# A change to a kernel

A Trainium2 kernel in Tile. Each change is traced through the code before it is run; then its result is given, and at the end why.

## The inputs

From the reference program:

~~~python
D_MODEL = 1024
BATCH = 1
SEQ = 2048
DEPTH = 1
D_MIX = D_MODEL
DN_WIDTH = D_MIX // 2
DN_HEADS = 4
DN_HEAD_DIM = DN_WIDTH // DN_HEADS
CONV_K = 4
DN_CHUNK = 64
SGU_WIDTH = D_MIX - DN_WIDTH
SGU_GROUPS = 4
SGU_GROUP_DIM = SGU_WIDTH // SGU_GROUPS
SGU_CHUNK = 128
IN_COLS = 4 * DN_WIDTH + 2 * DN_HEADS + 2 * SGU_WIDTH
MOE_GROUPS = 8
EXPERTS_PER_GROUP = 8
N_EXPERTS = MOE_GROUPS * EXPERTS_PER_GROUP
TOP_K = 2
D_EXPERT = D_MODEL // 2
MOE_BLOCK = 128
DEEPNORM_ALPHA = (2.0 * DEPTH) ** 0.25
DEEPNORM_BETA = (8.0 * DEPTH) ** -0.25
LN_EPS = 1e-5
RMS_EPS = 1e-6
kernel_name = "hybrid_deltanet_sgu_hmoe_deepnorm"
_first_inputs = setup_inputs
_narrow_inputs = setup_inputs
~~~

The reference program's inputs, by name, type and shape:

~~~text
x: float32 [1, 2048, 1024]
w_in: float32 [1, 1024, 3080]
conv_w: float32 [1, 4, 1536]
a_log: float32 [1, 4]
dt_bias: float32 [1, 4]
dn_norm_w: float32 [1, 128]
sgu_ln_g: float32 [1, 512]
sgu_ln_b: float32 [1, 512]
w_spatial: float32 [1, 4, 128, 128]
b_spatial: float32 [1, 4, 128]
w_out: float32 [1, 1024, 1024]
ln1_g: float32 [1, 1024]
ln1_b: float32 [1, 1024]
w_router_group: float32 [1, 1024, 8]
b_router_group: float32 [1, 8]
w_router_expert: float32 [1, 1024, 64]
b_router_expert: float32 [1, 64]
w_gate: float32 [1, 64, 1024, 512]
w_up: float32 [1, 64, 1024, 512]
w_down: float32 [1, 64, 512, 1024]
ln2_g: float32 [1, 1024]
ln2_b: float32 [1, 1024]
~~~

## The kernel

This version passes the check below. Parts that the changes do not touch are left out, as marked.

~~~python
import math
from contextlib import ExitStack
import numpy as np
import concourse.bass as bass
import concourse.tile as tile
from concourse import mybir
from concourse.masks import make_identity
F32 = mybir.dt.float32
FR = mybir.dt.float32r
BF = mybir.dt.bfloat16
I32 = mybir.dt.int32
U32 = mybir.dt.uint32
AF = mybir.ActivationFunctionType
OP = mybir.AluOpType
AX = mybir.AxisListType
PSUM = bass.MemoryType.PSUM
P = 128
D = 1024
S = 2048
NT = S // P
CH = 512
NCH = S // CH
TPC = CH // P
H = 4
KD = D // P
NE = 64
DE = 512
ALPHA = 2.0 ** 0.25
LN_EPS = 1e-5
RMS_EPS = 1e-6
ORDER = [g * 8 + j for j in range(8) for g in range(8)]
SENT = 4096
def bc(ap, shape):
    return ap.to_broadcast(shape)
def chain(*gens):
    for g in gens:
        yield from g
class Threads:
    def __init__(self):
        self.t = 0.0
        self.side = []
    def add(self, gen, prio, delay=0):
        s = [prio, self.t + delay, gen, True]
        self.side.append(s)
        self.side.sort(key=lambda x: x[0])
        return s
    def step(self, s):
        r = next(s[2], None)
        if r is None:
            s[3] = False
            self.side.remove(s)
            return
        pe, lat = r
        self.t = max(self.t, s[1]) + pe
        s[1] = self.t + lat
    def ready(self):
        for s in self.side:
            if s[1] <= self.t:
                return s
        return None
    def main(self, gen):
        for pe in gen:
            self.t += pe
            s = self.ready()
            n = 0
            while s is not None and n < 2:
                self.step(s)
                n += 1
                s = self.ready()
    def finish(self, *streams):
        self.until(lambda: not any(s[3] for s in (streams or self.side)))
    def until(self, cond):
        while not cond():
            s = self.ready()
            if s is None:
                s = min(self.side, key=lambda x: x[1])
            self.step(s)
class K:
    def __init__(self, tc, ins, out, scr):
        self.tc, self.nc, self.i, self.out, self.scr = tc, tc.nc, ins, out, scr
    def split(self, hi, lo, src):
        nc = self.nc
        nc.scalar.activation(hi, src, AF.Copy)
        nc.vector.tensor_tensor(lo, src, hi.bitcast(F32), OP.subtract)
    def mm3(self, out, xh, xl, wh, wl, start, stop):
        nc = self.nc
        nc.tensor.matmul(out, xh, wh, start=start, stop=False)
        nc.tensor.matmul(out, xh, wl, start=False, stop=False)
        nc.tensor.matmul(out, xl, wh, start=False, stop=stop)
    def consts(self, pool):
        nc = self.nc
        self.ident = pool.tile([P, P], F32, name="ident")
        make_identity(nc, self.ident)
        self.half = pool.tile([P, 16], F32, name="half")
        nc.vector.memset(self.half, -0.5)
    def rpow(self, out, in_, w):
        self.nc.gpsimd.tensor_tensor(out, in_, self.half[:, :w], OP.pow)
    def mixer(self, base, keep, moe_load):
        tc, nc, I = self.tc, self.nc, self.i
        ident = self.ident
        hb = [P, H, P]
        CB = 16
        NB = P // CB
        W = TPC * H
        sh = [P, TPC, H]
        WP = 1040
        right = ExitStack()
        left = ExitStack()
        def pool(ctx, name, bufs, side, space=None):
            kw = {"space": space} if space is not None else {}
            return ctx.enter_context(tc.tile_pool(name=name, bufs=bufs, side=side, reuse_waits="tile", **kw))
# ... lines 112 to 121 left out
        def prefill():
            if prefills:
                dst, src = prefills.pop()
                nc.sync.dma_start(dst.rearrange("p (a b) -> p a b", b=512), src)
        def mask(m):
            return bc(m.unsqueeze(1), hb)
        def rows(v):
            return bc(v.unsqueeze(2), hb)
        class Feed:
            def __init__(f, wp, pieces, parts, depth=2, ahead=2, width=WP):
                f.parts, f.width = parts, width
                f.wp, f.src, f.raw, f.out, f.depth, f.ahead = wp, list(pieces), [], [], depth, ahead
                f.next_load = f.next_split = f.next_get = 0
                f.limit = len(f.src)
            def load(f):
                while f.next_load < len(f.src) and f.next_load < f.next_split + f.depth:
                    ap, n, width, dst = f.src[f.next_load]
                    r = f.wp.tile([P, f.width], F32, tag="raw", bufs=f.depth, name="wr")
                    rv = r[:, :n * width].rearrange("p (k n) -> p k n", k=n)
                    nc.sync.dma_start(rv, ap)
                    f.raw.append(rv)
                    f.next_load += 1
            def split(f):
                ap, n, width, dst = f.src[f.next_split]
                if dst is None:
                    hi = f.wp.tile([P, f.width], FR, tag="hi", bufs=f.parts, name="whi")[:, :n * width].rearrange("p (k n) -> p k n", k=n)
                    lo = f.wp.tile([P, f.width], FR, tag="lo", bufs=f.parts, name="wlo")[:, :n * width].rearrange("p (k n) -> p k n", k=n)
                else:
                    hi, lo = dst()
                f.load()
                self.split(hi, lo, f.raw.pop(0))
                f.out.append((hi, lo))
                f.next_split += 1
                f.load()
            def get(f):
                f.next_get += 1
                while f.next_split < min(f.limit, f.next_get + f.ahead):
                    f.split()
                return f.out.pop(0)
        GV = [(0, 4), (4, 4)]
        def xtile():
            return (xp.tile([P, 2, CH], FR, tag="xh", name="xh"), xp.tile([P, 2, CH], FR, tag="xl", name="xl"))
        def pieces(c):
            xq = [(I["xT"][c, :, 2 * q:2 * q + 2, :], 2, CH, xtile) for q in range(4)]
            wv = [(I["w_v"][0, :, k:k + n, :], n, 260, None) for k, n in GV]
            pcs = [xq[0], wv[0], xq[1], xq[2], wv[1], xq[3]]
            pcs += [(I["w_v"][1, :, k:k + n, :], n, 260, None) for k, n in GV]
            pcs += [(I["w_q"][16 + h], KD, P, None) for h in range(H)]
            pcs += [(I["w_q"][m], KD, P, None) for m in range(16)]
            return pcs
        feed = Feed(wp, [p for c in range(NCH) for p in pieces(c)], 3)
# ... lines 173 to 175 left out
        ones = cp.tile([P, P], F32, name="ones")
        nc.vector.memset(ones, 1.0)
        tri = cp.tile([P, P], F32, name="tri")
        nc.gpsimd.affine_select(tri, ones, pattern=[[1, P]], compare_op=OP.is_ge, fill=0.0,
                                base=0, channel_multiplier=-1)
        gts = cp.tile([P, P], F32, name="gts")
        nc.gpsimd.affine_select(gts, ones, pattern=[[-1, P]], compare_op=OP.is_gt, fill=0.0,
                                base=0, channel_multiplier=1)
        convw = cp.tile([P, 12, 4], F32, name="convw")
        nc.sync.dma_start(convw, I["conv_w"])
        alog = cp.tile([P, H], F32, name="alog")
        nc.sync.dma_start(alog, I["a_log"].partition_broadcast(P))
        dtb = cp.tile([P, H], F32, name="dtb")
        nc.sync.dma_start(dtb, I["dt_b"].partition_broadcast(P))
        sgg = cp.tile([P, H], F32, name="sgg")
        nc.sync.dma_start(sgg, I["sgu_g"])
        sgb = cp.tile([P, H], F32, name="sgb")
        nc.sync.dma_start(sgb, I["sgu_b"])
        dnw = cp.tile([P, 1], F32, name="dnw")
        nc.sync.dma_start(dnw, I["dn_w"])
        wsT = cp.tile(hb, F32, name="wsT")
        nc.sync.dma_start(wsT, I["w_sp"])
        cst = cp.tile(hb, F32, name="cst")
        nc.sync.dma_start(cst.rearrange("p g t -> p (g t)"), I["b_sp"].partition_broadcast(P))
        zero = cp.tile([P, 512], F32, name="zero")
        fill = cp.tile([P, 512], I32, name="fill")
        blk = {P: ones}
        bm = {}
        id16 = cp.tile([P, CB, CB], F32, name="id16")
        hpos = cp.tile([P, 16], F32, name="hpos")
        carry = cp.tile([P, 12, 3], F32, name="carry")
        St = [sp.tile(hb, F32, name=f"S{z}", bufs=1) for z in range(2)]
        def setup():
# ... lines 209 to 215 left out
            for b in (16, 32, 64):
                t = cp.tile([P, P], F32, name=f"blk{b}")
# ... lines 218 to 224 left out
            for b in (16, 32, 64):
                t = cp.tile([P, P], F32, name=f"bm{b}")
# ... lines 227 to 232 left out
        def setup_cst():
            pr = psd.tile([P, 512], F32, tag="dn", name="prs")
            nc.tensor.matmul(pr, ones, wsT.rearrange("p g t -> p (g t)"), start=True, stop=True)
            for g in range(H):
                nc.vector.scalar_tensor_tensor(cst[:, g, :], pr[:, g * P:(g + 1) * P], sgb[:, g:g + 1], cst[:, g, :],
                                               OP.mult, OP.add)
# ... lines 239 to 246 left out
        def four(lhsT, rhs, name):
            p = psd.tile(hb, F32, tag="dn", name=name)
            for h in range(H):
                nc.tensor.matmul(p[:, h, :], lhsT(h), rhs(h), start=True, stop=True)
            return p
        def tfour(src, name):
            p = psd.tile(hb, F32, tag="dn", name=name)
            for h in range(H):
                nc.tensor.transpose(p[:, h, :], src(h), ident)
            return p
        def sumsq(pt, out4):
            sq = tp.tile(hb, F32, tag="ta", bufs=5, name="sq")
            nc.scalar.activation(sq, pt, AF.Square)
            nc.vector.tensor_reduce(out4, sq, AX.X, OP.add)
        class O:
            pass
        def xsl(t, k, s):
            return t[k // 2][:, k % 2, s]
        def xpiece(o, q):
            while len(o.xh) <= q:
                h, l = o.feed.get()
                o.xh.append(h), o.xl.append(l)
        def tokmajor(o, width, fin):
            ps = [psb.tile([P, 512], F32, tag="big", name="pz") for _ in range(TPC)]
# ... lines 271 to 281 left out
        def chmajor(o, fin, last=False):
# ... lines 283 to 286 left out
            ps = psb.tile([P, 512], F32, tag="big", name="pm")
# ... lines 288 to 294 left out
        def conv(o, m, out):
            def fin(ps):
                pj = bp.tile([P, CH + 3], F32, tag="pj", name="pj")
                nc.gpsimd.tensor_copy(pj[:, :3], carry[:, m, :])
                nc.scalar.activation(pj[:, 3:], ps, AF.Copy)
                nc.scalar.activation(out, ps, AF.Copy, scale=convw[:, m, 3:4])
                nc.gpsimd.tensor_copy(carry[:, m, :], pj[:, CH:])
                for j in range(3):
                    nc.vector.scalar_tensor_tensor(out, pj[:, j:j + CH], convw[:, m, j:j + 1], out, OP.mult, OP.add)
                o.late = lambda: nc.scalar.activation(out, out, AF.Silu)
            return chmajor(o, fin)
        def start(c):
            o = O()
            o.c = c
            o.xh, o.xl, o.late, o.feed = [], [], None, feed
            feed.limit = (c + 1) * 28
            return o
        def main_a(o, prev, side, done):
            if prev is not None:
                done(prev.vp)
            o.ba = sp.tile([P, TPC, 8], F32, tag="ba", name="ba", bufs=1)
            o.vg = [bp.tile([P, 512], F32, tag="kv", name="vg", bufs=5) for _ in range(TPC)]
            def fin0(t, ps):
                nc.vector.tensor_copy(o.ba[:, t, :], ps[:, :8])
                nc.scalar.activation(o.vg[t][:, :252], ps[:, 8:260], AF.Gelu_apprx_tanh)
            def fin1(t, ps):
                nc.scalar.activation(o.vg[t][:, 252:], ps[:, :260], AF.Gelu_apprx_tanh)
            def finu(h):
                return lambda ps: nc.scalar.activation(o.uT[:, h, :], ps, AF.Gelu_apprx_tanh)
# ... lines 324 to 330 left out
            o.uT = bp.tile([P, H, CH], F32, tag="G", name="uT", bufs=1)
# ... lines 332 to 336 left out
        def main_b(o, prev, side, done):
# ... lines 338 to 340 left out
            for h in range(H):
# ... lines 342 to 344 left out
                ks.append(bp.tile([P, CH], F32, tag="kv", name="kT", bufs=5))
# ... lines 346 to 350 left out
            for h in range(H):
# ... lines 352 to 354 left out
                v = bp.tile([P, CH], F32, tag="kv", name="vT", bufs=5)
# ... lines 356 to 359 left out
            o.qT = [fp.tile([P, CH], F32, tag="qT", name="qT") for _ in range(H)]
# ... lines 361 to 366 left out
            o.zT = fp.tile([P, H, CH], F32, tag="zT", name="zT", bufs=1)
            def finz(h):
                def f(ps):
                    nc.scalar.activation(o.zT[:, h, :], ps, AF.Silu)
                    nc.vector.tensor_scalar(o.zT[:, h, :], o.zT[:, h, :], dnw, None, op0=OP.mult)
                return f
# ... lines 373 to 375 left out
        def gate_norm(o):
            o.mv, o.rs = [], []
            for t in range(TPC):
                mv = sp.tile([P, H, 2], F32, tag="mv", bufs=4, name="mv")
                for g in range(H):
                    st = sp.tile([P, 6], F32, tag="st", name="st")
                    nc.vector.bn_stats(st, o.vg[t][:, g * P:(g + 1) * P])
                    nc.vector.bn_aggr(mv[:, g, :], st)
                rs = sp.tile([P, H], F32, tag="rs", bufs=4, name="rs")
# ... lines 385 to 394 left out
        def gating(o):
            for t in range(TPC):
                pm = four(lambda g: o.vg[t][:, g * P:(g + 1) * P], lambda g: wsT[:, g, :], "pmx")
                yt = tp.tile(hb, F32, tag="ta", bufs=5, name="yts")
                for g in range(H):
                    nc.vector.scalar_tensor_tensor(yt[:, g, :], pm[:, g, :], sgg[:, g:g + 1], cst[:, g, :], OP.mult, OP.add)
                nc.vector.tensor_tensor(yt, yt, o.uT[:, :, t * P:(t + 1) * P], OP.mult)
                yield 870, 3000
                nc.sync.dma_start(self.scr["yT"][o.c, :, 4:8, t * P:(t + 1) * P], yt)
        def gates(o):
            ba = o.ba
            g3 = sp.tile(sh, F32, tag="g3", name="g3", bufs=1)
            ab = sp.tile(sh, F32, tag="gab", name="gab", bufs=1)
            mx = sp.tile(sh, F32, tag="gmx", name="gmx", bufs=1)
            be = sp.tile(sh, F32, tag="be", name="be", bufs=1)
            bsq = o.bsq = sp.tile(sh, F32, tag="bsq", name="bsq", bufs=1)
# ... lines 411 to 423 left out
            pg = psd.tile([P, 512], F32, tag="dn", name="pg")
# ... lines 425 to 427 left out
            o.eg = sp.tile([P, 3, TPC, H], F32, tag="eg", name="eg")
# ... lines 429 to 431 left out
            for t in range(TPC):
                gm = tp.tile(hb, F32, tag="ta", bufs=5, name="gm")
# ... lines 434 to 436 left out
            for t in range(TPC):
                pd = psd.tile([P, 512], F32, tag="dn", name="pd")
                nc.tensor.matmul(pd, gts, gms[t].rearrange("p h i -> p (h i)"), start=True, stop=True)
                d = fp.tile(hb, F32, tag="dec", name="dec")
# ... lines 441 to 445 left out
        def blocks(d):
            return d.rearrange("w b r s -> (b r) w s")
        def after(s):
            while s[3]:
                yield 0, 500
        def ktrans(o, ks):
            o.kt = [fp.tile(hb, F32, tag="kt", name="kt") for _ in range(TPC)]
            rk = o.rk = sp.tile(sh, F32, tag="rk", name="rk", bufs=1)
            for t in range(TPC):
                pt = tfour(lambda h: ks[h][:, t * P:(t + 1) * P], "ptk")
                nc.scalar.activation(o.kt[t], pt, AF.Copy)
                sumsq(pt, rk[:, t, :])
                yield 440, 500
        def kprep(o):
            o.ktT = []
            G = o.G = bp.tile([P, TPC, H, P], F32, tag="G", name="G", bufs=1)
            Gc = sp.tile([P, W, CB], F32, tag="Gc", name="Gc", bufs=1)
# ... lines 463 to 472 left out
            for t in range(TPC):
                p2 = tfour(lambda h: o.kt[t][:, h, :], "p2")
                kT = fp.tile(hb, F32, tag="ktT", name="ktT")
# ... lines 476 to 478 left out
            for t in range(TPC):
# ... lines 480 to 482 left out
                gd = tp.tile(hb, F32, tag="ta", bufs=5, name="gd")
# ... lines 484 to 488 left out
            L = sp.tile([P, CB, CB], F32, tag="L", name="L", bufs=1)
            nc.sync.dma_start(L, self.scr["blk"][0].rearrange("w b r s -> (w b) r s"))
            o.L = L
        def merge(o):
            yield 0, 5000
            Tt = sp.tile([P, CB, CB], F32, tag="Tt", name="Tt", bufs=1)
            nc.vector.tensor_copy(Tt, id16)
            pr = sp.tile([P, CB, CB], F32, tag="pr", name="pr", bufs=1)
# ... lines 497 to 500 left out
            Ti = sp.tile([P, CB, CB], F32, tag="Ti", name="Ti", bufs=1)
# ... lines 502 to 507 left out
            for z in range(2):
                d = sp.tile([P, W, CB], F32, tag=f"xy{z}", name=f"xy{z}", bufs=1)
# ... lines 510 to 513 left out
            def expand(t):
                XY = []
                for z in range(2):
                    m = bp.tile(hb, F32, tag="XY"[z], name="XY"[z])
                    for h in range(H):
                        nc.vector.tensor_tensor(m[:, h, :].rearrange("p (b s) -> p b s", s=CB),
                                                bc(XYc[z][:, t * H + h, :].unsqueeze(1), [P, NB, CB]),
                                                blk[CB].rearrange("p (b s) -> p b s", s=CB), OP.mult)
                    XY.append(m)
                return XY
            def bmask(t, b):
                B = bp.tile(hb, F32, tag="B", name="B")
                nc.gpsimd.tensor_tensor(B, o.G[:, t], mask(bm[b]), OP.mult)
                return B
            def q(B, X):
                p1 = four(lambda h: B[:, h, :], lambda h: X[:, h, :], "pq")
                Q = bp.tile(hb, F32, tag="Q", name="Q")
                nc.scalar.activation(Q, p1, AF.Copy)
                return Q
            def xq(X, Y, Q):
                p2 = four(lambda h: Y[:, h, :], lambda h: Q[:, h, :], "pxq")
                nc.vector.tensor_tensor(X, X, p2, OP.subtract)
            def tr(X, Y):
                p3 = tfour(lambda h: X[:, h, :], "py")
                nc.scalar.activation(Y, p3, AF.Copy)
            for t in range(0, TPC, 2):
                u = (t, t + 1)
                XY = [expand(v) for v in u]
                B = [bmask(v, 16) for v in u]
                yield 0, 3000
                for b in (16, 32, 64):
                    Q = []
# ... lines 546 to 548 left out
                    if b < 64:
                        B = [bmask(v, 2 * b) for v in u]
# ... lines 551 to 557 left out
                for z in range(2):
                    T = fp.tile(hb, F32, tag="T", name="T")
                    nc.gpsimd.tensor_tensor(T, XY[z][0], o.dec[t + z], OP.mult)
                    o.T[t + z] = T
        def vprep(o, vs):
            o.vb = []
            for t in range(TPC):
                pt = tfour(lambda h: vs[h][:, t * P:(t + 1) * P], "ptv")
                v = fp.tile(hb, F32, tag="vb", name="vb")
                nc.vector.tensor_tensor(v, pt, rows(o.bsq[:, t, :]), OP.mult)
                o.vb.append(v)
                yield 440, 0
        def qprep(o):
            o.rq = rq = sp.tile([P, TPC, H], F32, tag="rq", name="rq")
            for t in range(TPC):
                pt = tfour(lambda h: o.qT[h][:, t * P:(t + 1) * P], "ptq")
                sumsq(pt, rq[:, t, :])
                yield 440, 0
            rqf = rq.rearrange("p t h -> p (t h)")
            nc.vector.tensor_scalar(rqf, rqf, RMS_EPS, float(P), op0=OP.add, op1=OP.mult)
            self.rpow(rqf, rqf, W)
            o.rq2 = sp.tile([P, TPC, H], F32, tag="rq2", name="rq2")
            nc.vector.tensor_tensor(o.rq2, rq, rq, OP.mult)
        def attn(o):
            o.at = []
            for t in range(TPC):
                tsl = slice(t * P, (t + 1) * P)
                pa = four(lambda h: o.ktT[t][:, h, :], lambda h: o.qT[h][:, tsl], "pa")
                nc.vector.tensor_tensor(o.dec[t], pa, o.dec[t], OP.mult)
                o.at.append(o.dec[t])
                yield 870, 0
        def scan(o):
            o.outs = []
            SL = 3500
            def out(t, y, ro):
                nc.vector.tensor_tensor(ro, ro, o.rq[:, t, :], OP.mult)
                nc.vector.tensor_tensor(y, y, rows(ro), OP.mult)
                yield 0, 6000
                py = tfour(lambda h: y[:, h, :], "pyt")
                yt = tp.tile(hb, F32, tag="ta", bufs=5, name="ytd")
                nc.vector.tensor_tensor(yt, py, o.zT[:, :, t * P:(t + 1) * P], OP.mult)
                yield 440, 3000
                nc.sync.dma_start(self.scr["yT"][o.c, :, 0:4, t * P:(t + 1) * P], yt)
            for t in range(TPC):
                tsl = slice(t * P, (t + 1) * P)
                S0, S1 = St[t % 2], St[(t + 1) % 2]
                pp = four(lambda h: o.ktT[t][:, h, :], lambda h: S0[:, h, :], "pp")
                R = tp.tile(hb, F32, tag="R", bufs=1, name="R")
                nc.vector.tensor_tensor(R, pp, rows(o.eg[:, 0, t, :]), OP.mult)
                nc.vector.tensor_tensor(R, o.vb[t], R, OP.subtract)
                po = four(lambda h: o.qT[h][:, tsl], lambda h: S0[:, h, :], "po")
                nc.gpsimd.tensor_tensor(o.kt[t], o.kt[t], rows(o.eg[:, 1, t, :]), OP.mult)
                yield 1740, SL
                y = tp.tile(hb, F32, tag="o", name="o")
                nc.vector.tensor_tensor(y, po, rows(o.eg[:, 0, t, :]), OP.mult)
                pv = four(lambda h: o.T[t][:, h, :], lambda h: R[:, h, :], "pv")
                V = tp.tile(hb, F32, tag="V", bufs=1, name="V")
                nc.scalar.activation(V, pv, AF.Copy)
                yield 870, SL
                pS = four(lambda h: o.kt[t][:, h, :], lambda h: V[:, h, :], "pS")
                for h in range(H):
                    nc.vector.scalar_tensor_tensor(S1[:, h, :], S0[:, h, :], o.eg[:, 2, t, h:h + 1], pS[:, h, :],
                                                   OP.mult, OP.add)
                p4 = four(lambda h: o.at[t][:, h, :], lambda h: V[:, h, :], "p4")
                nc.vector.tensor_tensor(y, y, p4, OP.add)
                ro = sp.tile([P, H], F32, tag="ro", name="ro")
# ... lines 624 to 626 left out
                self.rpow(ro, ro, H)
                o.outs.append(run.add(out(t, y, ro), 1, 5000))
                yield 1740, SL
        run = Threads()
        o = start(0)
        setup()
        prev = None
        for c in range(NCH):
            if prev is not None:
                prev.sc = run.add(chain(after(prev.mrg), after(prev.qp), attn(prev), scan(prev)), 0)
            run.main(main_a(o, prev, run.add, run.finish))
            run.main(main_b(o, prev, run.add, run.finish))
            prev, o = o, (start(c + 1) if c + 1 < NCH else None)
        run.finish(prev.mrg, prev.qp)
        run.finish()
        while prefills:
            prefill()
        left.close()
        cp2 = pool(base, "o_c", 1, "left")
        yp = pool(base, "o_y", 4, "left")
        wp2 = pool(base, "o_w", 2, "left")
        bp2 = pool(base, "o_b", 2, "left")
        sp2 = pool(base, "o_s", 1, "left")
        g1 = cp2.tile([P, D], F32, name="g1")
        nc.sync.dma_start(g1, I["ln1_g"].partition_broadcast(P))
        b1 = cp2.tile([P, D], F32, name="b1")
        nc.sync.dma_start(b1, I["ln1_b"].partition_broadcast(P))
        wr = cp2.tile([P, KD, 72], F32, name="wr")
        nc.sync.dma_start(wr, I["w_r"])
        br = cp2.tile([P, 72], F32, name="br")
        nc.sync.dma_start(br, I["b_r"].partition_broadcast(P))
        io64 = cp2.tile([P, NE], F32, name="io64")
        nc.gpsimd.iota(io64, pattern=[[1, NE]], base=0, channel_multiplier=0, allow_small_or_imprecise_dtypes=True)
        tok = cp2.tile([P, NT], I32, name="tok")
        nc.gpsimd.iota(tok, pattern=[[P, NT]], base=0, channel_multiplier=1)
        tokm = cp2.tile([P, NT], F32, name="tokm")
        nc.gpsimd.iota(tokm, pattern=[[P, NT]], base=-SENT, channel_multiplier=1, allow_small_or_imprecise_dtypes=True)
        onesb = cp2.tile([P, P], BF, name="onesb")
        nc.vector.memset(onesb, 1.0)
        lts = cp2.tile([P, P], BF, name="lts")
        nc.gpsimd.affine_select(lts, onesb, pattern=[[1, P]], compare_op=OP.is_gt, fill=0.0,
                                base=0, channel_multiplier=-1)
        eacc = cp2.tile([P, NE], BF, name="eacc")
        nc.vector.memset(eacc, 0.0)
        scat = []
        def ytile(kp, n):
            return lambda: (yp.tile([P, 2, CH], FR, tag="yh", name="yh").rearrange("p a (b n) -> p (a b) n", n=n),
                            yp.tile([P, 2, CH], FR, tag="yl", name="yl").rearrange("p a (b n) -> p (a b) n", n=n))
        units = [(c, 0, TPC) for c in range(NCH - 1)] + [(NCH - 1, t, 2) for t in range(0, TPC, 2)]
        pcs = []
        for c, t0, nt in units:
            kp = 1024 // (nt * P)
            ysl = slice(t0 * P, (t0 + nt) * P)
            y = [(self.scr["yT"][c, :, k:k + kp, ysl], kp, nt * P, ytile(kp, nt * P)) for k in range(0, KD, kp)]
            if nt == TPC:
                w = [(I["w_out"][:, k:k + 2, z * 512:(z + 1) * 512], 2, 512, None) for z in range(2) for k in range(0, KD, 2)]
                pcs += [p for pr in zip(y, w) for p in pr] + w[4:]
            else:
                w = [(I["w_out"][:, k:k + 1, :], 1, D, None) for k in range(KD)]
                pcs += [y[0]] + w[:kp] + [y[1]] + w[kp:]
        feed = Feed(wp2, pcs, 3, width=1024)
        loads = []
        def main_c(o, side):
            c, t0, nt = o.unit
            kp, halves = 1024 // (nt * P), 1 if nt == TPC else 2
            o.xr, o.ln, o.done, yy = [], 0, 0, []
            o.st = sp2.tile([P, TPC, 2, 6], F32, tag="st", name="st2")
            def residual(t):
                if o.before is not None:
                    run.until(lambda: o.before.done > t or o.before.done == len(o.before.xr))
                tt = c * TPC + t0 + t
                o.xr.append(bp2.tile([P, D], F32, tag="xr", bufs=4, name="xr"))
                nc.sync.dma_start(o.xr[t], I["x"][tt * P:(tt + 1) * P, :])
            for z in range(0, 2, halves):
                ps = [[psb.tile([P, 512], F32, tag="big", name="po2") for _ in range(halves)] for _ in range(nt)]
                for k in range(KD):
                    if z == 0 and k % kp == 0:
                        yy.append(feed.get())
                    if halves == 2 or k % 2 == 0:
                        hi, lo = feed.get()
                    if z == 0 and 0 <= k - 4 < nt:
                        residual(k - 4)
                    for t in range(nt):
                        ts = slice(t * P, (t + 1) * P)
                        yh, yl = (v[:, k % kp, ts] for v in yy[k // kp])
                        for h in range(halves):
                            ws = (slice(None), 0, slice(h * 512, (h + 1) * 512)) if halves == 2 else (slice(None), k % 2)
                            self.mm3(ps[t][h], yh, yl, hi[ws], lo[ws], k == 0, k == KD - 1)
                        yield 650 * halves
                    if z == 1 and k < nt:
                        nc.vector.bn_stats(o.st[:, k, 0, :], o.xr[k][:, :512])
                    if loads:
                        loads.pop(0)()
                for t in range(nt):
                    for h in range(halves):
                        zz = slice((z + h) * 512, (z + h + 1) * 512)
                        nc.vector.scalar_tensor_tensor(o.xr[t][:, zz], o.xr[t][:, zz], ALPHA, ps[t][h], OP.mult, OP.add)
            side(norm(o), 1)
            bc = side(logits(o), 2, 14000)
            o.rt = side(chain(after(bc), *([after(o.before.rt)] if o.before is not None else []), route(o)), 3)
        def norm(o):
            c, t0, nt = o.unit
            mv = sp2.tile([P, TPC, 2], F32, tag="mv", name="mv2")
            rs = sp2.tile([P, 2, TPC], F32, tag="rs", name="rs2")
            for t in range(nt):
                for z in range(2):
                    if z == 1 or nt < TPC:
                        nc.vector.bn_stats(o.st[:, t, z, :], o.xr[t][:, z * 512:(z + 1) * 512])
                nc.vector.bn_aggr(mv[:, t, :], o.st[:, t])
            nc.vector.tensor_scalar(rs[:, 0, :nt], mv[:, :nt, 1], LN_EPS, None, op0=OP.add)
            self.rpow(rs[:, 0, :nt], rs[:, 0, :nt], nt)
            yield 0, 1000
            nc.vector.scalar_tensor_tensor(rs[:, 1, :nt], mv[:, :nt, 0], -1.0, rs[:, 0, :nt], OP.mult, OP.mult)
            for t in range(nt + 1):
                if t < nt:
                    nc.scalar.activation(o.xr[t], o.xr[t], AF.Identity, bias=rs[:, 1, t:t + 1], scale=rs[:, 0, t:t + 1])
                if t > 0:
                    xr = o.xr[t - 1]
                    nc.vector.tensor_tensor(xr, xr, g1, OP.mult)
                    (nc.gpsimd if t % 2 else nc.vector).tensor_tensor(xr, xr, b1, OP.add)
                    o.ln = t
                yield 0, 700
        def logits(o):
            c, t0, nt = o.unit
            t0 += c * TPC
            o.pl = psd.tile([P, TPC, 72], F32, tag="dn", name="pl")
            for t, xr in enumerate(o.xr):
                while o.ln <= t:
                    yield 0, 500
                hT = bp2.tile([P, KD, P], F32, tag="hT", name="hT")
                for z in range(2):
                    pt = tfour(lambda k: xr[:, (4 * z + k) * P:(4 * z + k + 1) * P], "pt")
                    nc.scalar.activation(hT[:, 4 * z:4 * z + 4, :], pt, AF.Copy)
                yield 880, 2500
                nc.sync.dma_start(self.scr["h"][(t0 + t) * P:(t0 + t + 1) * P, :], xr)
                o.done = t + 1
                for k in range(KD):
                    nc.tensor.matmul(o.pl[:, t, :], hT[:, k, :], wr[:, k, :], start=k == 0, stop=k == KD - 1)
                yield 1000, 0
        def route(o):
            c, t0, nt = o.unit
            lg = sp2.tile([P, TPC, 72], F32, tag="lg", name="lg")[:, :nt]
            nc.vector.tensor_tensor(lg, o.pl[:, :nt], bc(br.unsqueeze(1), [P, nt, 72]), OP.add)
            yield from self.route(c * TPC + t0, lg, sp2, psd, io64, tok, tokm, onesb, lts, eacc, scat)
        prev.sc = run.add(chain(attn(prev), scan(prev)), 0)
        before = None
        for u, unit in enumerate(units):
            o = O()
            o.unit, o.before = unit, before
            if u == 2:
                run.finish(prev.sc)
                run.finish(*prev.outs)
                right.close()
                moe_load()
                keep["ring"] = {i: [] for i in range(2)}
                loads = [lambda i=i, k=k: keep["ring"][i].append(self.load1(i, k)) for i in range(2) for k in range(12)]
            run.main(main_c(o, run.add))
            before = o
        while loads:
            loads.pop(0)()
        run.finish()
        pc = psd.tile([P, NE], F32, tag="dn", name="pc")
        nc.tensor.matmul(pc, onesb, eacc, start=True, stop=True)
# ... lines 790 to 792 left out
    def route(self, t0, lg, sp, psd, io64, tok, tokm, onesb, lts, eacc, scat):
        tc, nc = self.tc, self.nc
        T = lg.shape[1]
        def s3(n, tag, dt=F32):
            return sp.tile([P, TPC, n], dt, tag=tag, name=tag)[:, :T]
# ... lines 798 to 801 left out
        gf = s3(1, "gf")
        nc.vector.tensor_copy(gf, gi[:, :, 0:1])
        oh = s3(8, "oh")
        nc.vector.tensor_tensor(oh, bc(io64[:, 0:8].unsqueeze(1), [P, T, 8]), bc(gf, [P, T, 8]), OP.is_equal)
        ex = s3(8, "ex")
        nc.vector.tensor_tensor(ex, lg[:, :, 0:8], bc(gm[:, :, 0:1], [P, T, 8]), OP.subtract)
        nc.scalar.activation(ex, ex, AF.Exp)
        wm = s3(64, "wm")
        for t in range(T):
            nc.vector.tensor_tensor(wm[:, t, :].rearrange("p (g e) -> p g e", g=8),
                                    lg[:, t, 8:72].rearrange("p (g e) -> p g e", g=8),
                                    bc(oh[:, t, :].unsqueeze(2), [P, 8, 8]), OP.mult)
        yield 0, 1000
        wi = s3(8, "wi")
# ... lines 816 to 820 left out
        ee = s3(2, "ee")
        nc.vector.tensor_copy(ee, ei[:, :, 0:2])
        nc.vector.scalar_tensor_tensor(ee, bc(gf, [P, T, 2]), 8.0, ee, OP.mult, OP.add)
        d = s3(1, "d")
        nc.vector.tensor_tensor(d, em[:, :, 1:2], em[:, :, 0:1], OP.subtract)
        nc.scalar.activation(d, d, AF.Exp)
        E1, E2, EB = s3(64, "E1"), s3(64, "E2"), s3(64, "EB", BF)
        ib = bc(io64.unsqueeze(1), [P, T, NE])
        nc.vector.tensor_tensor(E1, ib, bc(ee[:, :, 0:1], [P, T, NE]), OP.is_equal)
        nc.vector.tensor_tensor(E2, ib, bc(ee[:, :, 1:2], [P, T, NE]), OP.is_equal)
        nc.vector.tensor_tensor(EB, E1, E2, OP.add)
        yield 0, 22000
        pp = psd.tile([P, T, NE], F32, tag="dn", name="pp2")
# ... lines 834 to 843 left out
        w2 = s3(2, "w2")
# ... lines 845 to 849 left out
        rec = sp.tile([P, TPC, 2, 4], I32, tag="rec", bufs=2, name="rec")[:, :T]
        nc.vector.tensor_copy(rec[:, :, :, 0], bc(tok[:, t0:t0 + T].unsqueeze(2), [P, T, 2]))
        nc.vector.tensor_copy(rec[:, :, :, 1].bitcast(F32), w2)
        yield 500, 0
# ... lines 854 to 858 left out
        row = sp.tile([P, TPC, 2], I32, tag="row", bufs=2, name="row")[:, :T]
# ... lines 860 to 862 left out
        nc.vector.tensor_scalar(key, po, float(P), float(NE), op0=OP.is_ge, op1=OP.mult)
# ... lines 864 to 866 left out
        tt = slice(t0, t0 + T)
        nc.vector.scalar_tensor_tensor(rec[:, :, :, 2], cf[:, :, ::-1], float(S), bc(tokm[:, tt].unsqueeze(2), [P, T, 2]), OP.mult, OP.add)
        nc.vector.tensor_scalar(rec[:, :, :, 2], rec[:, :, :, 2], SENT, None, op0=OP.add)
        nc.vector.tensor_tensor(key, cf[:, :, ::-1], bc(tokm[:, tt].unsqueeze(2), [P, T, 2]), OP.mult)
        nc.vector.tensor_scalar(rec[:, :, :, 3], key, float(SENT), None, op0=OP.add)
        for t in range(T):
            for j in range(2):
# ... lines 874 to 878 left out
                for other in scat:
                    tc.declare_no_dep(ins, other, reason="a row of the table belongs to one expert and one position")
                scat.append(ins)
    def phase3(self, ctx, keep):
        tc, nc, I = self.tc, self.nc, self.i
        cp = ctx.enter_context(tc.tile_pool(name="p3c", bufs=1))
        wp = ctx.enter_context(tc.tile_pool(name="p3w", bufs=3))
        tp = ctx.enter_context(tc.tile_pool(name="p3t", bufs=2))
        sp = ctx.enter_context(tc.tile_pool(name="p3s", bufs=4))
        ps_g = ctx.enter_context(tc.tile_pool(name="p3pg", bufs=4, space=PSUM))
        ps_d = ctx.enter_context(tc.tile_pool(name="p3pd", bufs=2, space=PSUM))
        ps_t = ctx.enter_context(tc.tile_pool(name="p3pt", bufs=2, space=PSUM))
        ident = self.ident
        slots, nb = keep["slots"], keep["nb"]
        NX = 3
        NL = 33
        NU = 6
        g2 = cp.tile([P, D], F32, name="g2")
        nc.sync.dma_start(g2, I["ln2_g"].partition_broadcast(P))
        b2 = cp.tile([P, D], F32, name="b2")
        nc.sync.dma_start(b2, I["ln2_b"].partition_broadcast(P))
        XG = [cp.tile([P, D], F32, name=f"XG{z}") for z in range(NX)]
# ... lines 901 to 904 left out
        def ioff(ap):
            return bass.IndirectOffsetOnAxis(ap=ap.bitcast(U32), axis=0)
        def gather(xg, idx):
            nc.gpsimd.indirect_dma_start(out=xg, out_offset=None, in_=self.scr["h"], in_offset=ioff(idx[:, 0:1]),
                                         bounds_check=S - 1, oob_is_err=False)
        scatters, gathers = [], []
        def order_free(ins, i, others, every):
            for j, other in others:
                if every or (i - j) % 8:
                    tc.declare_no_dep(ins, other, reason="other rows")
        def start_f(i, xg, idx):
            f = tp.tile([P, D], F32, tag="f", name="f", bufs=3)
            nc.scalar.activation(f, xg, AF.Copy, scale=ALPHA)
            if i is None or i >= 8:
                ins = nc.gpsimd.indirect_dma_start(out=f, out_offset=None, in_=sums, in_offset=ioff(idx[:, 3:4]),
                                                   bounds_check=S - 1, oob_is_err=False)
                if i is not None:
                    ins = getattr(ins, "ins", ins)
                    order_free(ins, i, scatters, False)
                    gathers.append((i, ins))
            return f
        def transp(xg):
            a = tp.tile([P, KD, P], FR, tag="xh", name="exh")
            b = tp.tile([P, KD, P], FR, tag="xl", name="exl")
            for z in range(2):
                pt = ps_t.tile([P, 4, P], F32, tag="tr", name="ept")
                for k in range(4):
                    nc.tensor.transpose(pt[:, k, :], xg[:, (4 * z + k) * P:(4 * z + k + 1) * P], ident)
                zs = slice(4 * z, 4 * z + 4)
                self.split(a[:, zs, :], b[:, zs, :], pt)
            return a, b
        def gate_up(x, ws, mid=None):
            xh, xl = x
            pg = ps_g.tile([P, DE], F32, tag="gu", name="pg3")
            pu = ps_g.tile([P, DE], F32, tag="gu", name="pu3")
            for k in range(KD):
                hi = wp.tile([P, D], FR, tag="hi", name="ehi")
                lo = wp.tile([P, D], FR, tag="lo", name="elo")
                self.split(hi, lo, ws[k])
                self.mm3(pg, xh[:, k, :], xl[:, k, :], hi[:, :DE], lo[:, :DE], k == 0, k == KD - 1)
                self.mm3(pu, xh[:, k, :], xl[:, k, :], hi[:, DE:], lo[:, DE:], k == 0, k == KD - 1)
                if k == 2 and mid is not None:
                    mid()
            sg = tp.tile([P, DE], F32, tag="sg", name="sg")
# ... lines 949 to 951 left out
        def down(sg, ws):
            pt = ps_t.tile([P, 4, P], F32, tag="tr", name="hpt")
            for k in range(4):
                nc.tensor.transpose(pt[:, k, :], sg[:, k * P:(k + 1) * P], ident)
            hT = tp.tile([P, 4, P], F32, tag="hT", name="hT3")
            nc.scalar.activation(hT, pt, AF.Copy)
            pd = [ps_d.tile([P, 512], F32, tag="dn", name="epd") for _ in range(2)]
            for k in range(4):
                for z in range(2):
                    nc.tensor.matmul(pd[z], hT[:, k, :], ws[8 + k][:, z * 512:(z + 1) * 512], start=k == 0, stop=k == 3)
            return pd
        def finish(i, pd, f, idx):
            w = idx[:, 1:2].bitcast(F32)
            st = sp.tile([P, 2, 6], F32, tag="st", name="st3")
# ... lines 966 to 969 left out
            mv = sp.tile([P, 2], F32, tag="mv", name="mv3")
            nc.vector.bn_aggr(mv, st)
            rs = sp.tile([P, 2], F32, tag="rs", name="rs3")
# ... lines 973 to 975 left out
            o = tp.tile([P, D], F32, tag="o", name="o3")
# ... lines 977 to 979 left out
            last = sp.tile([P, 1], I32, tag="last", name="last")
# ... lines 981 to 989 left out
        FI = AF.Copy
        ov = cp.tile([P, NE], F32, name="ov")
        cum = [cp.tile([P, NE], F32, name=f"cum{z}") for z in range(2)]
# ... lines 993 to 1001 left out
        nov = cp.tile([P, 1], I32, name="nov")
        nc.vector.tensor_copy(nov, src[:, NE - 1:NE])
        el = cp.tile([P, NL + 1], F32, name="el")
        bl = cp.tile([P, NL + 1], F32, name="bl")
        li = cp.tile([P, NL + 1], F32, name="li")
        nc.gpsimd.iota(li, pattern=[[1, NL + 1]], base=0, channel_multiplier=0, allow_small_or_imprecise_dtypes=True)
        for z in range(0, NL + 1, 16):
            n = min(16, NL + 1 - z)
            t = tp.tile([P, D], F32, tag="o", name="o3").rearrange("p (l e) -> p l e", e=NE)[:, :n]
# ... lines 1011 to 1016 left out
        pt64 = cp.tile([P, 1], F32, name="pt64")
        nc.gpsimd.iota(pt64, pattern=[[0, 1]], base=P * NE, channel_multiplier=NE, allow_small_or_imprecise_dtypes=True)
        nc.vector.scalar_tensor_tensor(bl, bl, float(P * NE), bc(pt64, [P, NL + 1]), OP.mult, OP.add)
        lists = [cp.tile([P, NL + 1, 13], I32, name=f"lists{z}") for z in range(2)]
        wrow = cp.tile([P, 12], F32, name="wrow")
# ... lines 1022 to 1027 left out
        tix = cp.tile([P, 2 * NU + 1, 4], I32, name="tix")
        nc.vector.memset(tix, SENT)
        def table(ix, ls):
            nc.gpsimd.indirect_dma_start(out=ix, out_offset=None, in_=self.scr["tab"], in_offset=ioff(ls[:, 12:13]),
                                         bounds_check=S * NE - 1, oob_is_err=False)
        we = I["w_e"].rearrange("e p k n -> (e p k) n")
        def load(i):
            if i < NE:
                return self.load(i)
            ws = []
            for k in range(12):
                r = self.rp.tile([P, D], F32, tag="raw", name="er")
                nc.gpsimd.indirect_dma_start(out=r, out_offset=None, in_=we, in_offset=ioff(lists[0][:, i - NE, k:k + 1]),
                                             bounds_check=NE * P * 12 - 1, oob_is_err=False)
                ws.append(r)
            return ws
        def sl(i):
            return slots[:, order[i], :] if i < NE else tix[:, i - NE, :]
        def run(lo, hi, wss):
            fs, ws = {}, dict(wss)
            def start(i):
                fs[i] = start_f(i if i < NE else None, XG[i % NX], sl(i))
# ... lines 1050 to 1056 left out
            def mid(i):
                if pend is not None:
                    finish(*pend)
                if i not in fs:
                    start(i)
# ... lines 1062 to 1090 left out
    def run(self):
        tc = self.tc
        with ExitStack() as ctx:
            cp = ctx.enter_context(tc.tile_pool(name="base", bufs=1, side="left"))
            self.consts(cp)
            keep = {"nb": cp.tile([P, NE], I32, name="nb"), "slots": cp.tile([P, NE, 4], I32, name="slots")}
# ... lines 1097 to 1103 left out
    def ring(self, ctx):
        self.rp = ctx.enter_context(self.tc.tile_pool(name="p3r", bufs=25, side="right", reuse_waits="tile"))
    def load1(self, i, k):
        r = self.rp.tile([P, D], F32, tag="raw", name="er")
        self.nc.sync.dma_start(r, self.i["w_e"][ORDER[i], :, k, :])
        return r
    def load(self, i):
        return [self.load1(i, k) for k in range(12)]
# ... lines 1112 to 1137 left out
_IN_ORDER = ["x", "xT", "w_q", "w_v", "conv_w", "w_sp", "b_sp", "sgu_g", "sgu_b", "dn_w", "a_log", "dt_b", "w_out",
             "ln1_g", "ln1_b", "ln2_g", "ln2_b", "w_r", "b_r", "w_e"]
def kernel(**inputs):
# ... lines 1141 to 1144 left out
    ins = {k: nc.dram_tensor("in_" + k, v.shape, F32, kind="ExternalInput").ap() for k, v in arrays.items()}
    out = nc.dram_tensor("out_0", (2 * S, D), F32, kind="ExternalOutput").ap()
# ... lines 1147 to 1155 left out
~~~

## The check

Each version is built for the chip and then run in the instruction-level simulator with its race detector on. The run must end, and the outputs must be finite and agree with the reference within bounds. A version can fail by a data race, a semaphore race, a deadlock, NaN or inf, wrong values, a read of memory that it has not written, or a refusal by the build. The simulator fills memory that was never written with NaN and refuses most reads of bytes that still belong to an earlier tile. Tile gives a tile its slot at its first write; tiles of one tag take their slots in the order in which the code first writes them, while other ready work may be reordered; a deadlock over slots is found when the kernel is built. The race detector takes semaphore waits and drains, with what follows from them, as order. Queue order serves between TensorE's matmuls and transposes, except in the row-tile case below; on another engine it does not order a compute instruction's write after an earlier compute instruction's read, whatever the distance. It also counts as data races, when nothing orders them, two engines on one PSUM bank and 32-partition quadrant, reads included; two matmuls from different row tiles of one tiling mode into one bank and quadrant; and two Pool instructions in which different Q7 cores both read or both write the same 16 partitions, the cores being counted from each operand's start partition. A wait on an engine's compute instruction covers its earlier compute instructions. Most reads of SBUF or PSUM bytes last written under another tensor's name are refused, padding included.

## Change 1, to the kernel above

~~~diff
--- before.py
+++ after.py
@@ -684,7 +684,7 @@
             else:
                 w = [(I["w_out"][:, k:k + 1, :], 1, D, None) for k in range(KD)]
                 pcs += [y[0]] + w[:kp] + [y[1]] + w[kp:]
-        feed = Feed(wp2, pcs, 3, width=1024)
+        feed = Feed(wp2, pcs, 2, ahead=1, width=1024)
         loads = []
         def main_c(o, side):
             c, t0, nt = o.unit
@@ -693,9 +693,9 @@
             o.st = sp2.tile([P, TPC, 2, 6], F32, tag="st", name="st2")
             def residual(t):
                 if o.before is not None:
-                    run.until(lambda: o.before.done > t or o.before.done == len(o.before.xr))
+                    run.until(lambda: o.before.done > t - 2 or o.before.done == len(o.before.xr))
                 tt = c * TPC + t0 + t
-                o.xr.append(bp2.tile([P, D], F32, tag="xr", bufs=4, name="xr"))
+                o.xr.append(bp2.tile([P, D], F32, tag="xr", bufs=6, name="xr"))
                 nc.sync.dma_start(o.xr[t], I["x"][tt * P:(tt + 1) * P, :])
             for z in range(0, 2, halves):
                 ps = [[psb.tile([P, 512], F32, tag="big", name="po2") for _ in range(halves)] for _ in range(nt)]
@@ -704,8 +704,12 @@
                         yy.append(feed.get())
                     if halves == 2 or k % 2 == 0:
                         hi, lo = feed.get()
-                    if z == 0 and 0 <= k - 4 < nt:
-                        residual(k - 4)
+                    if z == 0 and k < nt:
+                        if k < 2:
+                            residual(k)
+                    if z == 0 and k >= KD - 2:
+                        for t in range(k - KD + 4, nt, 2):
+                            residual(t)
                     for t in range(nt):
                         ts = slice(t * P, (t + 1) * P)
                         yh, yl = (v[:, k % kp, ts] for v in yy[k // kp])
@@ -722,7 +726,7 @@
                         zz = slice((z + h) * 512, (z + h + 1) * 512)
                         nc.vector.scalar_tensor_tensor(o.xr[t][:, zz], o.xr[t][:, zz], ALPHA, ps[t][h], OP.mult, OP.add)
             side(norm(o), 1)
-            bc = side(logits(o), 2, 14000)
+            bc = side(logits(o), 2, 19000)
             o.rt = side(chain(after(bc), *([after(o.before.rt)] if o.before is not None else []), route(o)), 3)
         def norm(o):
             c, t0, nt = o.unit
@@ -799,12 +803,14 @@
         for t in range(T):
             nc.vector.max(gm[:, t, :], lg[:, t, 0:8])
             nc.vector.max_index(gi[:, t, :], gm[:, t, :], lg[:, t, 0:8])
+        yield 0, 500
         gf = s3(1, "gf")
         nc.vector.tensor_copy(gf, gi[:, :, 0:1])
         oh = s3(8, "oh")
         nc.vector.tensor_tensor(oh, bc(io64[:, 0:8].unsqueeze(1), [P, T, 8]), bc(gf, [P, T, 8]), OP.is_equal)
         ex = s3(8, "ex")
         nc.vector.tensor_tensor(ex, lg[:, :, 0:8], bc(gm[:, :, 0:1], [P, T, 8]), OP.subtract)
+        yield 0, 500
         nc.scalar.activation(ex, ex, AF.Exp)
         wm = s3(64, "wm")
         for t in range(T):
@@ -818,12 +824,14 @@
         for t in range(T):
             nc.vector.max(em[:, t, :], wi[:, t, :])
             nc.vector.max_index(ei[:, t, :], em[:, t, :], wi[:, t, :])
+        yield 0, 500
         ee = s3(2, "ee")
         nc.vector.tensor_copy(ee, ei[:, :, 0:2])
         nc.vector.scalar_tensor_tensor(ee, bc(gf, [P, T, 2]), 8.0, ee, OP.mult, OP.add)
         d = s3(1, "d")
         nc.vector.tensor_tensor(d, em[:, :, 1:2], em[:, :, 0:1], OP.subtract)
         nc.scalar.activation(d, d, AF.Exp)
+        yield 0, 500
         E1, E2, EB = s3(64, "E1"), s3(64, "E2"), s3(64, "EB", BF)
         ib = bc(io64.unsqueeze(1), [P, T, NE])
         nc.vector.tensor_tensor(E1, ib, bc(ee[:, :, 0:1], [P, T, NE]), OP.is_equal)
@@ -841,6 +849,7 @@
         pg = s3(1, "pg")
         nc.vector.tensor_reduce(pg, ex, AX.X, OP.add)
         nc.vector.reciprocal(pg, pg)
+        yield 500, 500
         w2 = s3(2, "w2")
         r = s3(1, "r")
         nc.vector.tensor_scalar(r, d, 1.0, None, op0=OP.add)
@@ -850,12 +859,13 @@
         rec = sp.tile([P, TPC, 2, 4], I32, tag="rec", bufs=2, name="rec")[:, :T]
         nc.vector.tensor_copy(rec[:, :, :, 0], bc(tok[:, t0:t0 + T].unsqueeze(2), [P, T, 2]))
         nc.vector.tensor_copy(rec[:, :, :, 1].bitcast(F32), w2)
-        yield 500, 0
+        yield 0, 500
         po = s3(2, "po")
         nc.vector.tensor_tensor(E1, E1, pp, OP.mult)
         nc.vector.tensor_reduce(po[:, :, 0:1], E1, AX.X, OP.add)
         nc.vector.tensor_tensor(E2, E2, pp, OP.mult)
         nc.vector.tensor_reduce(po[:, :, 1:2], E2, AX.X, OP.add)
+        yield 0, 500
         row = sp.tile([P, TPC, 2], I32, tag="row", bufs=2, name="row")[:, :T]
         rowv = s3(2, "rowv", I32)
         nc.vector.scalar_tensor_tensor(rowv, po, float(NE), ee, OP.mult, OP.add)
@@ -864,6 +874,7 @@
         nc.vector.tensor_tensor(key, key, ee, OP.add)
         nc.vector.tensor_tensor(cf[:, :, 0:1], key[:, :, 0:1], key[:, :, 1:2], OP.is_lt)
         nc.vector.tensor_scalar(cf[:, :, 1:2], cf[:, :, 0:1], -1.0, 1.0, op0=OP.mult, op1=OP.add)
+        yield 0, 500
         tt = slice(t0, t0 + T)
         nc.vector.scalar_tensor_tensor(rec[:, :, :, 2], cf[:, :, ::-1], float(S), bc(tokm[:, tt].unsqueeze(2), [P, T, 2]), OP.mult, OP.add)
         nc.vector.tensor_scalar(rec[:, :, :, 2], rec[:, :, :, 2], SENT, None, op0=OP.add)
~~~

### Trace

1. The hunks, in diff order.
- `Feed(wp2, pcs, 2, ahead=1, width=1024)`: tags `hi` and `lo` in `o_w` go from 3 to 2 slots, and one piece is split ahead instead of two.
- `residual`: the guard becomes `done > t - 2`, and tag `xr` goes from 4 to 6 slots.
- Calls to `residual`: at k = 0, 1 for t = 0, 1, and at k = 6, 7 for t = 2, 3.
- `logits` starts after 19000 instead of 14000.
- `route`: seven new yields, and `yield 500, 0` becomes `yield 0, 500`.

2. Space. `xr` gains two [128, 1024] fp32 tiles, 2 × 4096 = 8192 bytes a partition. `hi` and `lo` each lose one 4096-byte tile, also 8192 bytes. All of these pools are on the left, so the sum does not move. `raw` still has `depth` = 2 slots.

3. Are two `hi`/`lo` slots enough? `get` raises `next_get` and then splits `while f.next_split < min(f.limit, f.next_get + f.ahead)`, so getting piece g splits through piece g+1. For a four-tile unit the order is y0 w0 y1 w1 y2 w2 y3 w3 w4 w5 w6 w7.
- k = 0: get y0 splits y0 and w0; get w0 splits y1.
- k = 2: get y1 splits w1; get w1 splits y2. The matmuls of w0 were emitted at k = 0 and 1.
- z = 1, k = 0: get w4 splits w5, which takes the slot of w3, last used at z = 0, k = 7.
- z = 1, k = 6: get w7 splits the next unit's y0.

For a two-tile unit the order is y0 w0..w3 y1 w4..w7. Getting w1 splits w2 into w0's slot, and w0's matmuls were emitted at k = 0. Never more than the current and the next weight piece are live, so two slots suffice.

4. The y tiles. A four-tile unit holds y0..y3 in the four slots of `o_y` through z = 1. The next y0 is split at z = 1, k = 6, when `yy[0]` was last read at k = 1. With less lookahead this split falls no earlier than before. The DRAM reads of `yT` also fall no earlier: loads run to `next_split + depth`, and `next_split` is smaller or equal. Chunk 3's rows are completed by `run.finish(prev.sc)` and `run.finish(*prev.outs)` at u = 2, ahead of any load for unit 3. No load precedes its store.

5. Indices of the residual calls. With nt = 4, k = 0 and 1 give t = 0 and 1. At k = 6, `range(2, 4, 2)` gives 2; at k = 7, `range(3, 4, 2)` gives 3. Appends come in the order 0, 1, 2, 3, so `o.xr[t]` names the tile just appended. With nt = 2 the ranges `range(2, 2, 2)` and `range(3, 2, 2)` are empty, and the two tiles come from k = 0, 1. Every `xr` exists before the `scalar_tensor_tensor` after the k loop and before the z = 1 `bn_stats`. The outer `t` is rebound by `for t in range(nt)` before its next use.

6. Slots of `xr`, counted over all units: unit 0 is 0–3, unit 1 is 4–7, unit 2 is 8–11, unit 3 is 12–13, unit 4 is 14–15. Tile n reuses the slot of n-6.
- Unit 1: 4 and 5 take new slots; 6 needs tile 0 and waits `done > 0`; 7 needs tile 1 and waits `done > 1`. These match.
- Unit 2: 8 and 9 need tiles 2 and 3 of unit 0, while the guard on unit 1 is trivially true. Unit 1 forced `done` of unit 0 to 2 by k = 7. Its z = 1 then adds 32 × 650 = 20800, against roughly 2 × 4380 for the two remaining tiles, so they are expected to be emitted already. 10 and 11 need tiles 4 and 5 and wait for them.
- Unit 3: 12 and 13 need tiles 6 and 7 of unit 1; unit 2's z = 1 leaves the same room.
- Unit 4: 14 and 15 need tiles 8 and 9 of unit 2, but the guard looks at unit 3 with t - 2 < 0 and passes at once.

7. Does unit 4 ask before unit 2 is emitted as done? Unit 3 is 16 × 1300 = 20800 of main time plus some side time. Unit 2's `logits` is ready at 19000, and its first `done = 1` comes some 880 + 2500 later. So the load into tile 14 can well be written in the code ahead of the `scr["h"]` store that reads tile 8. The old guard did not leave this gap.

8. Can that give stale data or a cycle? Tile gives tile 14 a slot at its first write, and tile 8's release depends on all its accessors, later-written ones included; so the load waits and no byte of tile 8 is overwritten early. For a deadlock, the remaining accessors of tile 8 would have to depend on tile 14. They are `tfour` into `dn` and the `h` store. Tile 14's first reader is the `scalar_tensor_tensor` after unit 4's k loop, 20800 later. Unit 2's four tiles need about 19000 + 4 × 4380 = 36500 from its end, and unit 4's loop ends past 41600. Thus the `dn` and `hT` writes for tiles 8 and 9 are placed before anything that needs tile 14. The blocked load shares the sync queue with the `h` store, but other ready work may pass it when the order is chosen, unless the code fixes that engine's order. No cycle closes.

9. `run.until` in units 1 and 2: if nothing is ready, `min(self.side, ...)` is stepped and `t` jumps. The awaited `logits` is in `side`, so the list is not empty and `done` rises. The larger delay alters only `s[1]`.

10. Yields in `route`. Do two routes interleave on the single-slot tags of `o_s`? `after(o.before.rt)` holds unit u's route until the previous one has ended, so `E1`, `ex`, `d`, `eacc` and `scat` have one user at a time. Each new yield is a two-element tuple as `step` unpacks. No instruction moves relative to another within the route.

11. PSUM held over the yields. `pp` now waits through one more yield before `E1 * pp`, and `pl` of units 3 and 4 may wait for route 2. Releasing `pp` takes only Vector work already supplied with `E1` and `E2`. Releasing `pl` takes the `lg` add, whose slot frees after the earlier route's `lg` reads, the last visible being `wm`. None of these instructions takes a fresh `dn` slot itself, though route 2, which `pl` may wait for, takes its `pp` from `dn`. The Trainium skill's PSUM page warns about two engines on one bank and quadrant; each `dn` tile is padded to its own bank and Tile serialises same-bank pairs, so the longer hold adds no overlap. Parts of `route` are left out; the verdict rests on the printed lines.

12. Weighing. Weights, y tiles, indices, space and route order hold. The riskiest new access is unit 4's load into `xr` tile 14 at k = 0 with no effective guard; the all-accessors release of tile 8, together with tile 14's first reader standing after unit 4's k loop, closes it. The residual risk is a slot deadlock at build. The forecast is a pass.

Verdict before the run: it passes the check (chance of passing: 77 in 100).

### Result

The version deadlocked.

~~~text
DeadlockException: Deadlock detected!
Tile xr_9628 (needed by I-9629, InstDMACopy from kernel.py::699) is waiting for a slot of tag 'xr' (without tag= or offset=, a tile's tag is its name) of pool 'o_b' (bufs=6); all of that tag's slots are held by xr_8755, xr_8785, xr_9008, xr_9046, xr_9323, xr_9359.
Tile er_10527 (needed by I-10528, InstDMACopy from kernel.py::1119) is waiting for a slot of tag 'raw' of pool 'p3r' (bufs=25); all of that tag's slots are held by er_10525, er_8783, er_8805, er_8836, er_8886, er_8957, er_8971, er_9035, er_9073, er_9124, er_9172, er_9217, er_9232, er_9252, er_9266, er_9286, er_9300, er_9351, er_9379, er_9404, er_9455, er_9495, er_9551, er_9571, er_9605.
If the tiles on a line above must be live at the same time, raise bufs= for their tag or give some of them another tag.
  line 1158, in kernel: with tile.TileContext(nc) as tc:
~~~

## Trying a fix

The first line says that xr_9628, written by the load in `residual`, finds six holders. With 16 tiles and the interleaved er numbers, they are tiles 8 to 13: units 2 and 3. So xr_9628 is tile 14, unit 4's first, and needs tile 8. Its guard reads only unit 3, where `done > t - 2` passes at once. Unit 3 lasts 20800, but unit 2's `logits` starts after 19000 and needs about 3380 more before its `h` store. The load is therefore written before tile 8's last readers, and likely stands in their way. The guard line, paired with `bufs=6`, set this off. The er_10527 line likely only follows. A repair can finish tile n-6 in code order whichever unit owns it; walking back through `before` does so for every unit.

~~~diff
--- before.py
+++ after.py
@@ -693,6 +693,9 @@
             o.st = sp2.tile([P, TPC, 2, 6], F32, tag="st", name="st2")
             def residual(t):
-                if o.before is not None:
-                    run.until(lambda: o.before.done > t - 2 or o.before.done == len(o.before.xr))
+                n, b = t - 6, o.before
+                while b is not None:
+                    n += len(b.xr)
+                    run.until(lambda: b.done > n or b.done == len(b.xr))
+                    b = b.before
                 tt = c * TPC + t0 + t
                 o.xr.append(bp2.tile([P, D], F32, tag="xr", bufs=6, name="xr"))
~~~

For unit 4 the walk gives t - 4 for unit 3 and t for unit 2, so tile 8's store is written before tile 14's load; for unit 2 it asks t - 2 of unit 1 and all of unit 0. Six slots and the late `logits` stay. The new risk is that `run.until` pulls side work forward at k = 0, which shifts `dn` order near route 1. A cycle through left-out lines would survive, but a pass is likelier. Chance of passing: 70 in 100.

The patched version passed the check.

The run confirms that writing tile n-6's store before tile n's load cures the deadlock in the check; the patched version was not run on a chip. The six slots and late `logits` stay, but unit 4 gives up some freedom to delay unit 2's `logits`. The forecast's "all of unit 0" holds for t = 1, 2 and 3, while t = 0 asks `done > 2`. No run isolates the edge that blocked tile 8's release, or the new yields.

## Why change 1 failed

The deciding point, from the code and the runs: unit 4's slot request came in the code before the last readers of tile 8, whose slot it needed. A request written that early can deadlock, though it need not always do so. Which edge then kept that tile from being released is not named by the message.

Before the change, four slots made tile 14 take the slot of tile 10, and the guard asked unit 3 for `done > 0`. That wait likely pulled unit 2's equal-priority, earlier-added `logits` along first.

On a chip. The build stops while the instructions are being ordered, so no program exists and nothing reaches a chip.

The trace in hindsight. Steps 6 and 7 found the exact place: tiles 14 and 15 need 8 and 9 "but the guard looks at unit 3 with t - 2 < 0 and passes at once". Step 8 dismissed it with "No cycle closes". It assumed that "other ready work may pass" makes a slot request written before its predecessor's last reader harmless, and it checked a time estimate instead of asking for a guard that puts tile 8's last reader first. The printed `done` counter exists to enforce that order, but for unit 4 it is read on unit 3, not on the owner of tiles 8 and 9, and the bounds of -2 and -1 are met at once.

Step 7's "The old guard did not leave this gap" holds, but the step did not say why.

Step 12 called the all-accessors release a closing reason. It prevents an overwrite, but it is also what makes the load wait. The space and loop counts stand.

To carry over. When a change alters `bufs` of a rotating tag or the point where its tiles are first written, compute for every tile which earlier tile's slot it takes and check that the guard waits for that tile's last reader to be written. A guard tied to the previous unit, or one that is true at once, should count as a deadlock risk.
